# A change to a kernel

A Trainium2 kernel in Tile. Each change is traced through the code before it is run; then its result is given, and at the end why.

## The inputs

From the reference program:

~~~python
D_MODEL = 1024
BATCH = 1
SEQ = 2048
DEPTH = 1
D_MIX = D_MODEL
N_GROUPS = 4
GROUP = D_MIX // N_GROUPS
HEAD_DIM = 64
LRU_BLOCKS = GROUP // HEAD_DIM
LRU_BLOCK_DIM = GROUP // LRU_BLOCKS
LRU_CONV = 4
LRU_C = 8.0
SC_CONV = 3
FOX_HEADS = GROUP // HEAD_DIM
NSA_HEADS = GROUP // HEAD_DIM
CMP_LEN = 32
CMP_STRIDE = 16
CMP_HIDDEN = 128
SLC_BLOCK = 64
SLC_TOPK = 16
WINDOW = 512
Q_BLOCK = 128
REL_BUCKETS = 32
REL_MAX_DIST = 128
D_FF = ((8 * D_MODEL // 3 + 255) // 256) * 256
NEG_INF = -1e30
BIG = 1e30
RMS_EPS = 1e-6
C_LRU_X = 0
C_LRU_G = C_LRU_X + GROUP
C_SC_B = C_LRU_G + GROUP
C_SC_C = C_SC_B + GROUP
C_SC_X = C_SC_C + GROUP
C_FOX_Q = C_SC_X + GROUP
C_FOX_K = C_FOX_Q + GROUP
C_FOX_V = C_FOX_K + GROUP
C_FOX_F = C_FOX_V + GROUP
C_NSA_Q = C_FOX_F + FOX_HEADS
C_NSA_KV = C_NSA_Q + GROUP
C_NSA_G = C_NSA_KV + 6 * HEAD_DIM
N_IN = C_NSA_G + 3 * NSA_HEADS
kernel_name = "hymba_style_hybrid_lru_conv_fox_nsa"
_drawn_inputs = setup_inputs
def setup_inputs(seed: int = 0) -> dict:
    key = jax.random.key(seed)
    ks = jax.random.split(key, 24)
    f32 = jnp.float32
    nl = DEPTH
    def nrm(k, shape, scale):
        return jax.random.normal(k, shape, f32) * scale
    u = jax.random.uniform(ks[7], (nl, GROUP), f32, 0.9, 0.999)
    return {
        'x': jax.random.normal(ks[0], (BATCH, SEQ, D_MODEL), f32),
        'norm_mix': 1.0 + nrm(ks[1], (nl, D_MODEL), 0.02),
        'w_in': nrm(ks[2], (nl, D_MODEL, N_IN), D_MODEL ** -0.5),
        'lru_conv_w': nrm(ks[3], (nl, LRU_CONV, GROUP), LRU_CONV ** -0.5),
        'lru_conv_b': nrm(ks[4], (nl, GROUP), 0.02),
        'lru_w_gates': nrm(ks[5], (nl, 2, LRU_BLOCKS, LRU_BLOCK_DIM, LRU_BLOCK_DIM), LRU_BLOCK_DIM ** -0.5),
        'lru_b_gates': nrm(ks[6], (nl, 2, GROUP), 0.02),
        'lru_lambda': jnp.log(u) - jnp.log1p(-u),
        'sc_conv_w': nrm(ks[8], (nl, SC_CONV, GROUP), SC_CONV ** -0.5),
        'fox_f_bias': 3.0 + nrm(ks[9], (nl, FOX_HEADS), 0.1),
        'fox_qk_norm': 1.0 + nrm(ks[10], (nl, 2, HEAD_DIM), 0.02),
        'nsa_qk_norm': 1.0 + nrm(ks[11], (nl, 4, HEAD_DIM), 0.02),
        'nsa_cmp_pos': nrm(ks[12], (nl, 2, CMP_LEN, HEAD_DIM), 0.1),
        'nsa_cmp_w1': nrm(ks[13], (nl, 2, CMP_LEN, HEAD_DIM, CMP_HIDDEN), (CMP_LEN * HEAD_DIM) ** -0.5),
        'nsa_cmp_w2': nrm(ks[14], (nl, 2, CMP_HIDDEN, HEAD_DIM), CMP_HIDDEN ** -0.5),
        'nsa_gate_bias': nrm(ks[15], (nl, 3 * NSA_HEADS), 0.02),
        'rel_bias': nrm(ks[16], (REL_BUCKETS, NSA_HEADS), 0.2),
        'out_norm': 1.0 + nrm(ks[17], (nl, N_GROUPS, GROUP), 0.02),
        'w_out': nrm(ks[18], (nl, D_MIX, D_MODEL), D_MIX ** -0.5),
        'norm_ffn': 1.0 + nrm(ks[19], (nl, D_MODEL), 0.02),
        'w_gate_up': nrm(ks[20], (nl, D_MODEL, 2 * D_FF), D_MODEL ** -0.5),
        'w_down': nrm(ks[21], (nl, D_FF, D_MODEL), D_FF ** -0.5),
    }
def setup_inputs(seed=0):
    import zlib
    import numpy as np
    out = dict(_drawn_inputs(seed))
    spreads = {}
    factors = {'lru_b_gates': 8.0,
     'fox_f_bias': 39.216,
     'fox_qk_norm': 6.906,
     'nsa_qk_norm': 7.197,
     'nsa_gate_bias': 8.0,
     'out_norm': 3.703,
     'norm_ffn': 5.117,
     'rel_bias': 4.051}
    for name, (base, spread) in spreads.items():
        noise = np.random.default_rng([zlib.crc32(name.encode()), seed]).standard_normal(out[name].shape)
        drawn = base * np.exp(spread * noise) if base else spread * noise
        out[name] = __import__('jax').numpy.asarray(drawn.astype(out[name].dtype))
    for name, factor in factors.items():
        out[name] = (out[name] * factor).astype(out[name].dtype)
    return out
~~~

## The kernel

This version passes the check below. Parts that the changes do not touch are left out, as marked.

~~~python
import itertools
import math
from contextlib import ExitStack
import numpy as np
import concourse.bass as bass
import concourse.tile as tile
from concourse import mybir
from concourse.masks import make_identity
from concourse._compat import with_exitstack
F32 = mybir.dt.float32
F32R = mybir.dt.float32r
AF = mybir.ActivationFunctionType
# ... lines 13 to 15 left out
T = 2048
D = 1024
NT = T // 128
KD = D // 128
G = 256
DFF = 2816
NF = DFF // 128
# ... lines 23 to 31 left out
R_FQ, R_FK, R_NQ, R_KC, R_KSW, R_POS = 46, 47, 48, 49, 50, 51
# ... lines 33 to 58 left out
    def __init__(self, engine, time, key, fn, after=(), take=(), use=(), more=0.0, then=None):
        self.engine, self.time, self.key, self.fn, self.then = engine, time, key, fn, then
# ... lines 61 to 69 left out
class Plan:
# ... lines 71 to 95 left out
    def run(self):
        while True:
            best = None
            for engine, ops in self.cand.items():
                starts = [(t, op) for op in ops for t in (self.start_of(op),) if t is not None]
                if starts:
                    t0 = min(t for t, _ in starts)
                    t, op = min(((t, op) for t, op in starts if t <= t0 + SLACK), key=lambda x: (x[1].key, x[0]))
                    if best is None or t0 < best[0]:
                        best = t0, t, op
            if best is None:
                break
            _, t, op = best
            self.cand[op.engine].remove(op)
            op.start, op.end = t, t + op.time
            self.free[op.engine] = op.end
            self.order.append(op)
            if op.then:
                op.then(op)
            for b in op.take:
                b.ring.taken.append(b)
            for b in op.use:
                b.left -= 1
                b.end = max(b.end, op.end + op.more)
            for n in op.next:
                n.left -= 1
                lag = 0.0 if n.engine == op.engine == "PE" else AFTER.get(op.engine, 0.0) + BEFORE.get(n.engine, 0.0)
                n.ready = max(n.ready, op.end + op.more + lag)
                if n.left == 0:
                    self.cand.setdefault(n.engine, []).append(n)
        assert len(self.order) == self.count, "operations wait for each other"
        for op in sorted(self.order, key=lambda op: op.start):
            op.fn()
# ... lines 129 to 133 left out
def f(ap):
    return ap.bitcast(F32)
@with_exitstack
def kernel_body(ctx, tc, x, norm_mix, w_in, lru_conv_w, lru_conv_b, lru_w_gates, lru_b_gates,
# ... lines 138 to 141 left out
    PE, ACT, DVE, POOL, SP = nc.tensor, nc.scalar, nc.vector, nc.gpsimd, nc.sync
    x2, out2 = x[0], out[0]
    w_in2, w_out2, wgu, wdn = w_in[0], w_out[0], w_gate_up[0], w_down[0]
    const = ctx.enter_context(tc.tile_pool(name="const", bufs=1, reuse_waits="tile"))
    dram = ctx.enter_context(tc.tile_pool(name="dram", bufs=1, space=DRAM))
# ... lines 147 to 151 left out
    xf_d = [dram.tile([7, KD // 2, 128, 512], F32, name=f"xf_d{b}") for b in range(2)]
    hf_d = [[dram.tile([7, 128, 512], F32, name=f"hf_d{b}_{k}") for k in range(NF // 2)] for b in range(2)]
    tw_d = [dram.tile([4, 128, 512], F32, name=f"tw_d{k}") for k in range(NF // 2)]
# ... lines 155 to 162 left out
    held = BC.enter_context(tc.tile_pool(name="held", bufs=1, reuse_waits="tile"))
# ... lines 164 to 173 left out
        PE.matmul(ps, ah, bh, start=start, stop=False)
        PE.matmul(ps, ah, bl, start=False, stop=False)
        PE.matmul(ps, al, bh, start=False, stop=stop)
    def log1p(acc, e, z, s):
        DVE.tensor_scalar(acc, e, 2.0, None, op0=OP.add)
# ... lines 179 to 185 left out
        DVE.scalar_tensor_tensor(acc, acc, 2.0, z, op0=OP.mult, op1=OP.mult)
    def newton(r, ms, tmp):
        DVE.scalar_tensor_tensor(tmp, ms, EPS, r, op0=OP.add, op1=OP.mult)
        DVE.scalar_tensor_tensor(tmp, tmp, -0.5, r, op0=OP.mult, op1=OP.mult)
        DVE.scalar_tensor_tensor(r, tmp, 1.5, r, op0=OP.add, op1=OP.mult)
    def rstd(dst, ssq, tmp, mean):
        DVE.tensor_scalar(ssq, ssq, mean, None, op0=OP.mult)
# ... lines 193 to 195 left out
    with ExitStack() as A:
        xp = A.enter_context(tc.tile_pool(name="xp", bufs=1, reuse_waits="tile"))
        tri = xp.tile([128, 128], F32, name="tri")
        DVE.memset(tri, 1.0)
        POOL.affine_select(tri, tri, pattern=[[1, 128]], compare_op=OP.is_ge, fill=0.0, base=0, channel_multiplier=-1)
        flg = xp.tile([128, NT, 16], F32, name="flg")
        xh, xl = [], []
        for b in range(4):
            xh.append(xp.tile([128, KD, 512], F32R, name=f"xh{b}"))
            xl.append(xp.tile([128, KD, 512], F32R, name=f"xl{b}"))
        wk = A.enter_context(tc.tile_pool(name="wk", bufs=1, reuse_waits="tile"))
        def wload(pool, name, ui):
            raw = pool.tile([128, KD, 128], F32, name="wraw", tag=name, bufs=2)
# ... lines 209 to 223 left out
        with ExitStack() as A1:
            wj = A1.enter_context(tc.tile_pool(name="wj", bufs=1, reuse_waits="tile"))
            s1 = A1.enter_context(tc.tile_pool(name="s1", bufs=1, reuse_waits="tile"))
            xs = A1.enter_context(ExitStack())
            xs_pool = xs.enter_context(tc.tile_pool(name="xs", bufs=4, reuse_waits="tile"))
# ... lines 229 to 231 left out
            xt = {}
            def load_x(i):
                xt[i] = xs_pool.tile([128, D], F32, name="xt")
# ... lines 235 to 242 left out
            def wchunk(g, q):
                raw = s1.tile([128, 2, 512], F32, name="raw", bufs=2)
# ... lines 245 to 296 left out
            def x_block(b):
                step = 1 if b == 0 else 4
# ... lines 299 to 313 left out
            def rows(g, t):
# ... lines 315 to 328 left out
            def qk_done(g, t, z):
# ... lines 330 to 340 left out
                def turn():
# ... lines 342 to 344 left out
                    hl = s1.tile([128, 2, 512], F32R, name="hl", tag="e2", bufs=2)
                    parts = [(0, 256, qgain[:, 0:1]), (256, 512, col(R_FK))] if g == 0 else \
# ... lines 347 to 356 left out
            ws = {}
# ... lines 358 to 387 left out
        wr = A.enter_context(tc.tile_pool(name="wr", bufs=2, reuse_waits="tile"))
        with ExitStack() as A2:
            tm = A2.enter_context(tc.tile_pool(name="tm", bufs=2, reuse_waits="tile"))
# ... lines 391 to 393 left out
            psk = A2.enter_context(tc.tile_pool(name="psk", bufs=1, space=PSUM, reuse_waits="tile"))
# ... lines 395 to 397 left out
            def drain():
                todo = later[:]
                del later[:]
                for fn in todo:
                    fn()
# ... lines 403 to 412 left out
            def y_out(g, c, j, y, sq):
# ... lines 414 to 417 left out
                def sums():
# ... lines 419 to 426 left out
                hl = tm.tile([128, 2, 512], F32R, name="hl")
# ... lines 428 to 457 left out
            def compress():
                for i in range(2):
# ... lines 460 to 464 left out
                    hp = psk.tile([128, 512], F32, name="kps")
# ... lines 466 to 500 left out
            def fox_decay():
# ... lines 502 to 512 left out
                on = t1.tile([128, 128], F32, name="on", tag="hg")
# ... lines 514 to 516 left out
                def sums():
# ... lines 518 to 528 left out
            def lru_setup():
                DVE.memset(wg, 0.0)
                for c in range(2):
                    for g in range(2):
                        for hh in range(2):
                            hs = slice(hh * 64, (hh + 1) * 64)
# ... lines 535 to 563 left out
            def lrux_block(c, zx, j):
# ... lines 565 to 570 left out
                ACT.copy(xr[:, 3:515], zx)
# ... lines 572 to 577 left out
                def fin():
# ... lines 579 to 583 left out
                    it = tm.tile([128, 2, 512], F32, name="it", tag="hl")
# ... lines 585 to 598 left out
                later.append(fin)
            def lrug_block(c, zg, j):
# ... lines 601 to 609 left out
                later.append(fin)
            def scx_block(c, z, j):
                if j == 0:
                    newfull(f"u{c}")
                ACT.copy(full[f"u{c}"][:, j * 512:(j + 1) * 512], z)
            def scc_block(c, z, j):
                tt = tm.tile([128, 516], F32, name="tt", tag="a")
                if j == 0:
                    DVE.memset(tt[:, 0:2], 0.0)
                else:
                    DVE.tensor_copy(tt[:, 0:2], state["tt"][:, 512:514])
                state["tt"] = tt
                js = slice(j * 512, (j + 1) * 512)
                u = full[f"u{c}"][:, js]
                DVE.tensor_mul(tt[:, 2:514], z, u)
                DVE.tensor_scalar(u, tt[:, 2:514], col(R_SCW + 4 + c), None, op0=OP.mult)
                for k in (1, 0):
                    DVE.scalar_tensor_tensor(u, tt[:, k:k + 512], col(R_SCW + 2 * k + c), u, op0=OP.mult,
                                             op1=OP.add)
            def scb_block(c, z, j):
                js = slice(j * 512, (j + 1) * 512)
# ... lines 631 to 635 left out
                later.append(fin)
# ... lines 637 to 647 left out
            wos = [(k, n) for k in range(KD) for n in range(2)]
            raws = {2: wload(wr, "wraw", 2)}
            for ui, j in steps:
                fn, arg = units[ui]
                if fn is scx_block and arg == 0 and j == 0:
                    bias_tables()
                z = proj(ws[ui], j)
# ... lines 655 to 658 left out
                if j == 3:
                    if ui + 2 < len(units):
                        ws[ui + 2] = wsplit(raws.pop(ui + 2), ui + 2)
                    if ui + 3 < len(units):
                        raws[ui + 3] = wload(wr, "wraw", ui + 3)
                if ui > 4 and wos:
                    wo_prep(*wos.pop(0))
                drain()
                fn(arg, z, j)
            drain()
            drain()
# ... lines 670 to 672 left out
    yc = yo.tile([128, NT, 256], F32, name="yc")
    yd = yo.tile([128, NT, 256], F32, name="yd")
    with ExitStack() as B:
# ... lines 676 to 687 left out
        B.enter_context(tc.manual_schedule(engines={mybir.EngineType.PE, mybir.EngineType.Activation,
                                                    mybir.EngineType.DVE, mybir.EngineType.Pool,
                                                    mybir.EngineType.SP}))
# ... lines 691 to 696 left out
        def buf(name):
# ... lines 698 to 719 left out
        POOL.affine_select(cf, cf, pattern=[[-1, 128]], compare_op=OP.is_ge, fill=BIG, base=0, channel_multiplier=1)
        POOL.tensor_copy(cm, cf)
        POOL.tensor_copy(identr, ident)
        def tables():
# ... lines 724 to 744 left out
            for engine, key, time, fn in (("Pool", 0, 2.2, base), ("SP", 1, 2.0, load), ("Pool", 4, 2.2, skewed),
                                          ("Pool", 5, 0.5, blocks)):
                op = add(engine, time, key, fn, after=[op] if op else [], more=3.0 if fn is load else 0.0)
            return op
        tabop = tables()
        class Load:
            def __init__(self, name, key, shape, pool, tag, parts, seconds):
                self.buf = buf(name)
                def fn():
                    self.tile = pool.tile(shape, F32R, name=tag, tag=tag)
                    for dst, src in parts(f(self.tile)):
                        SP.dma_start(dst, src)
                self.op = add("SP", 0.5, key, fn, take=[self.buf], more=seconds)
        def load_k(ft, half, key):
            hs = slice(half * 64, (half + 1) * 64)
            return Load("k", key, [128, T], kk, "k",
                        lambda k: [(k[0:64], qk_d[ft, 0, hs, :]), (k[64:128], qk_d[ft, 1, hs, :])], 4.0)
        def load_v(i, key):
            return Load("v", key, [128, NT, 128], kv, "v",
                        lambda v: [(v, v_d[i].rearrange("(t p) d -> p t d", p=128))], 5.0)
        def load_q(ft, half, b, n, key, name="q", pool=qp, tag="q"):
            hs = slice(half * 64, (half + 1) * 64)
            src = qk_d[ft][:, hs, b * n:(b + 1) * n].rearrange("a p t -> p a t")
            return Load(name, key, [128, 2, n], pool, tag, lambda q: [(q[0:64], src), (q[64:128], src)], 4.0)
        def split(key, tp, turn, tpb, sel):
            phb, plb, pfb = buf("ph"), buf("pl"), buf("pf")
            def new(x, dt=F32R):
                tp[x] = pq.tile([128, 2, 256], dt, name=x, tag=x, bufs=NPF if x == "pf" else NPH)
            def first():
                x = "ph" if tp["way"] == 0 else "pf"
                new(x, F32 if tp["way"] else F32R)
                for ix, _ in sel:
                    ACT.copy(tp[x][ix], tp["tp"][ix])
                if tp["way"] == 2:
                    new("ph")
                    ACT.copy(tp["ph"], tp["tp"])
            def second():
                if tp["way"] == 1:
                    new("ph")
                    DVE.tensor_copy(tp["ph"], tp["pf"])
                elif tp["way"] == 0:
                    new("pl")
                    for ix, _ in sel:
                        DVE.tensor_sub(tp["pl"][ix], tp["tp"][ix], f(tp["ph"][ix]))
            def third():
                if tp["way"]:
                    new("pl")
                    POOL.tensor_sub(tp["pl"], tp["pf"], f(tp["ph"]))
            a = add("Activation", sum(0.05 + 0.00083 * n for _, n in sel), key, first, take=[pfb], use=[tpb], after=[turn])
            d = add("DVE", 0.34, key, second, take=[phb], use=[pfb, tpb], after=[a])
            p = add("Pool", 1.23, key, third, take=[plb], use=[pfb, phb], after=[d])
            def choose(op):
                d.time = sum(0.07 + 0.00104 * n for _, n in sel)
                ways = [dict(Activation=a.time, DVE=d.time)]
                if len(sel) == 1 and sel[0][1] == 512 and plan.pool < POOLED:
                    ways += [dict(Activation=a.time, DVE=0.34), dict(Activation=2 * a.time)]
# ... lines 801 to 817 left out
        def to_rows(key, c, oc, o, ob_in, last, r, y, new, rop, before):
            obb, tpb, tb = buf("ob"), buf("tp"), buf("t")
            def copy():
                c["ob"] = sm.tile([128, 256], F32, name="ob", tag="ob", bufs=4)
                ACT.copy(c["ob"], oc[o])
# ... lines 823 to 833 left out
            def fold():
                t = c["t"]
                if new:
# ... lines 837 to 840 left out
            def choose(op):
                way["act"] = plan.best(op, [dict(DVE=0.34), dict(Activation=0.34)])
                if way["act"]:
                    d.engine = "Activation"
            way = {}
            a = add("Activation", 0.27, key, copy, take=[obb], use=[ob_in], after=[last])
            p = add("PE", 0.22, key, turn, take=[tpb], use=[obb], after=[a], then=choose)
            d = add("DVE", 0.34, key + 1, scale, take=[tb], use=[tpb], after=[p, rop])
            return add("Pool", 0.42 if new else 0.94, key + 1, fold, use=[tb], after=[d] + before)
# ... lines 850 to 852 left out
        def add_unit(u, s0):
# ... lines 854 to 859 left out
            for a in range(2):
# ... lines 861 to 863 left out
                pads.append(pad)
                if u["near"] and w == 5:
                    parts = [(0, 3), (3, 2)]
                else:
                    cuts = sorted({0, w} | set(range(4 - pad, w, 4)))
                    parts = [(p, x - p) for p, x in zip(cuts, cuts[1:])]
                order += [(n, a, p, pw, w) for n, (p, pw) in enumerate(parts)]
                for x in range(0, w + pad, 8):
                    P[a][x // 8] = buf("P")
                if u["sel"] and qt >= 8:
# ... lines 874 to 878 left out
                    bb = buf("bt")
                    prev["bt"] = [add("Pool", 1.23, lead - 1, both, take=[bb],
                                      after=[tabop, selop[qt]] + prev["bt"])]
                    summed.append((bb, prev["bt"][0]))
            lastT = [None, None]
            for n, a, p, pw, w in sorted(order):
# ... lines 885 to 890 left out
                Sb = buf("S")
                def score(a=a, qt=qt, b0=b0, pw=pw, m=m, more=more, n=n):
                    S = c["S", a, n] = pss.tile([128, 512], F32, name="S", tag="S")
                    qs = slice((qt % 4) * 128, (qt % 4) * 128 + 128)
# ... lines 895 to 912 left out
                S = add("PE", 0.107 * (max(m, 2) + len(more)), lead + n * 0.01, score, take=[Sb],
                        use=[u["k"].buf, u["q"].buf],
# ... lines 915 to 923 left out
                if p + pw == w:
                    for x in P[a]:
# ... lines 926 to 932 left out
                        exps[a][x] = add("Activation", exp_time(c1 - c0), s0 - ELEAD + 0.1 * x, expo, use=[P[a][x]],
                                         after=[lastT[a]])
            def recip():
                r = c["r"] = sm.tile([128, 2], F32, name="r", tag="r")
                DVE.reciprocal(r, c["sum"][:, 0])
                if u["gate"] is not None:
                    DVE.tensor_mul(r, r, gates[:, q0:q0 + 2, u["gate"]])
            def sums():
# ... lines 941 to 944 left out
            if len(allx) > 2:
                allx = [add("Pool", 0.15 * (len(allx) - 2), s0, sums, after=allx)]
# ... lines 947 to 949 left out
            rop = add("DVE", 0.1 if u["gate"] is None else 0.35, s0 + len(groups) - 1, recip, after=allx)
            ob = buf("o")
            for gi, g in enumerate(groups):
                s = s0 + gi
                tpb = buf("tp")
                cells = [(si, a, sl[a] - los[a] + pads[a]) for si, sl in enumerate(g) for a in range(2) if sl[a] is not None]
# ... lines 956 to 961 left out
                used = sorted({(a, kt // 8) for _, a, kt in cells})
                runs = []
                for si, sl in enumerate(g):
                    if sl[0] == sl[1]:
                        runs.append((si, sl[0], slice(0, 256)))
                    else:
                        runs += [(si, sl[a], slice(a * 128, (a + 1) * 128)) for a in range(2) if sl[a] is not None]
                A = slice(None)
                if len(g) == 2 and g[1][0] is not None:
                    sel = [((A, A, A), 512)]
                else:
                    sel = [((A, si, A), 256) if sl[0] is not None else ((A, si, slice(128, 256)), 128)
                           for si, sl in enumerate(g)]
                last = gi == len(groups) - 1
                def pv(runs=runs, tp=tp, gi=gi, last=last):
                    if gi == 0:
                        c["o"] = obank[:, next(turns) % 2]
                    todo = [(si, kt, cs, x) for si, kt, cs in runs for x in ("ph", "pl")]
                    for i, (si, kt, cs, x) in enumerate(todo):
                        PE.matmul(c["o"][:, cs], u["v"].tile[:, kt, :], tp[x][:, si, cs], start=gi == 0 and i == 0,
# ... lines 982 to 985 left out
                phb, plb, done = split(s, tp, tr, tpb, sel)
                prev["pv"] = [add("PE", 0.214 * len(runs), s - 0.5, pv,
                                  take=[] if gi else [ob], use=[u["v"].buf, phb, plb] + ([ob] if gi else []),
                                  after=done + [u["v"].op] + prev["pv"])]
            to_rows(s, c, c, "o", ob, prev["pv"][0], lambda: c["r"], u["y"][:, q0:q0 + 2, h * 64:(h + 1) * 64], u["new"],
                    rop, [] if u["new"] else [yops[u["pair"], h]])
# ... lines 992 to 995 left out
        def fox_units(s):
            for h in range(4):
# ... lines 998 to 1002 left out
                for g in range(4):
                    tpb = buf("tp")
                    cb.append(buf(("c", g)))
# ... lines 1006 to 1011 left out
                    def copy(g=g, crow=crow):
                        ACT.copy(crow[g], crow["tp", g])
                    key = s - LEAD - 4 + g
                    p = add("PE", 0.434, key, turn, take=[tpb, cb[-1]])
                    cops.append(add("Activation", 0.48, key, copy, use=[tpb, cb[-1]], after=[p]))
                for p in range(8):
                    if p and p % 2 == 0:
                        q = load_q(h // 2, h % 2, p // 2, 512, s - LEAD - 12)
                    u = dict(pair=p, lo=lambda qt: 0, q=q, k=k, v=v, h=h, y=yc, new=True, gate=None, near=False, sel=False,
# ... lines 1021 to 1032 left out
        def nsa_units(s):
# ... lines 1034 to 1036 left out
            for early in (True, False):
                for h in range(4):
                    for p in range(8) if early else range(4, 8):
                        if p % 2 == 0:
                            q = load_q(4 + h // 2, h % 2, p // 2, 512, s - LEAD - 12)
                        if (p < 4) == early:
                            u = dict(pair=p, lo=lambda qt: 0, q=q, k=ks, v=vs, h=h, y=yd, new=False, gate=4 + h,
# ... lines 1044 to 1048 left out
                        if early:
                            u = dict(pair=p, lo=lambda qt: max(qt - 4, 0), q=q, k=kw, v=vw, h=h, y=yd, new=False,
                                     gate=8 + h, near=True, sel=False,
# ... lines 1052 to 1056 left out
        def add_cmp(p, s):
            q0 = 2 * p
            qs = [load_q(4 + h // 2, h % 2, p, 256, s - 10, ("qc", h), cp, f"qc{h}") for h in range(4)]
            Pb = buf("Pc")
# ... lines 1061 to 1063 left out
            for a in range(2):
                for g in range(2):
                    Sb = buf("S")
                    def score(a=a, g=g):
                        if a == g == 0:
                            for n in ("sums", "rr", "rg", "mn", "th"):
# ... lines 1070 to 1083 left out
                    def expo(a=a, g=g):
                        for h in (2 * g, 2 * g + 1):
                            P = c["P"][:, a, h]
                            ACT.activation(P, P, AF.Exp, bias=c["mn"][:, a, h:h + 1], scale=-1.0,
                                           accum_out=c["sums"][:, a, h:h + 1])
                    key = s + 2 * a + g
                    S = add("PE", 0.43, key, score, take=[Sb], use=[qs[2 * g].buf, qs[2 * g + 1].buf],
# ... lines 1091 to 1095 left out
                    exps.append(add("Activation", 0.77, key, expo, use=[Pb], after=[b]))
            def norm():
                DVE.tensor_scalar(c["rr"], c["sums"], TINY, None, op0=OP.max)
                DVE.reciprocal(c["rr"], c["rr"])
                DVE.tensor_mul(c["rg"], c["rr"], gates[:, q0:q0 + 2, 0:4])
                if p >= 4:
                    DVE.tensor_scalar(c["th"], c["sums"], TINY, None, op0=OP.mult)
            rop = add("DVE", 0.7, s + 6, norm, after=exps)
            for g in range(2):
                tpb = buf("tp")
# ... lines 1106 to 1112 left out
                phb, plb, done = split(s + 8 + 3 * g, tp, tr, tpb, [((slice(None),) * 3, 512)])
                for i in range(2):
                    h = 2 * g + i
                    ob = buf("tp")
# ... lines 1117 to 1125 left out
            for a in range(2):
                pb = buf("ps")
                prevop = None
                for h in range(4):
# ... lines 1130 to 1141 left out
                    tb = buf("tm")
                    prevop = add("DVE", 0.2, key, keep, take=[tb], use=[Pb], after=[rop] + ([prevop] if h else []))
                    prevop = add("Pool", 0.45, key, weigh, take=[pb] if h == 0 else [], use=[tb, Pb], after=[prevop])
                    if h:
                        prevop = add("Pool", 0.42, key, gather, use=[tb, pb], after=[prevop])
                selop[q0 + a] = add("DVE", 2.5, s + 16 + 2 * a, lambda a=a: select(q0 + a, c["ps", a]), use=[pb],
                                    after=[prevop])
        def select(qt, ps):
            v = [ps[:, i:i + 125:4] for i in range(5)]
            a = cp.tile([128, 32], F32, name="sa")
            b = cp.tile([128, 32], F32, name="sb", tag="sb")
            DVE.tensor_add(a, v[1], v[2])
            DVE.tensor_add(a, a, v[3])
            DVE.tensor_add(b, v[0], v[4])
            DVE.tensor_scalar(b, b, 16.0, None, op0=OP.mult)
            DVE.scalar_tensor_tensor(a, a, 32.0, b, op0=OP.mult, op1=OP.add)
            w = slice(31 - 2 * qt, 63 - 2 * qt)
            DVE.tensor_max(a, a, sf[:, w])
            DVE.tensor_tensor(a, a, sc[:, w], op=OP.min)
            DVE.memset(a[:, 0:1], BIG)
            m = cp.tile([128, 2, 8], F32, name="m8", tag="m8")
            DVE.max(m[:, 0], a)
            DVE.match_replace(b, m[:, 0], a, -3e38)
            DVE.max(m[:, 1], b)
            DVE.match_replace(a, m[:, 1], b, -3e38)
            DVE.tensor_scalar(selm[:, qt - 8], a, -2e38, BIG, op0=OP.is_gt, op1=OP.mult)
        s0 = 0
        for p in range(8):
            add_cmp(p, 14 + SIDE * p)
        nsa_units(fox_units(0))
        plan.run()
        if stop == "B":
            return dict(yc=yc, yd=yd, selm=selm)
    HK = KD // 2
    HT = T // 2
# ... lines 1177 to 1183 stand in the diff
    def x_factor(half, i, x, pool, tag, bufs):
        parts = []
        for k in (0, 2):
            raw = pool.tile([128, 2, 512], F32, name="xraw", tag=tag, bufs=bufs)
            SP.dma_start(raw, xf_d[half][i, k:k + 2].rearrange("k p t -> p k t"))
            parts.append(raw)
        yield
        for k, raw in zip((0, 2), parts):
            ACT.copy(x[0][:, k:k + 2], raw)
            DVE.tensor_sub(x[1][:, k:k + 2], raw, f(x[0][:, k:k + 2]))
        yield
    def to_factors(t, xo, y, s, sub):
        half, j = t // 8, t % 4
        to = xf_d[half][:, :, :, j * 128:(j + 1) * 128]
        def store(i, n, src):
            SP.dma_start(to[i:i + n].rearrange("c k p t -> p (c k) t"), src)
        if t // 4 % 2 == 0:
            store(A11, 2, xo)
            return
        SP.dma_start(y, to[A11:A11 + 2].rearrange("c k p t -> p (c k) t"))
        s1, s2 = s[:, 0:HK], s[:, HK:KD]
        sub.tensor_add(s1, xo[:, 0:HK], xo[:, HK:KD])
        store(A22, 1, xo[:, HK:KD])
        sub.tensor_sub(s2, s1, y[:, 0:HK])
        store(S1, 2, s)
        sub.tensor_sub(xo[:, 0:HK], y[:, 0:HK], xo[:, 0:HK])
        store(S3, 1, xo[:, 0:HK])
        sub.tensor_sub(y[:, HK:KD], y[:, HK:KD], s2)
        store(S4, 1, y[:, HK:KD])
    with ExitStack() as C:
        w0 = C.enter_context(tc.tile_pool(name="w0", bufs=1, reuse_waits="tile"))
        mp = C.enter_context(tc.tile_pool(name="mp", bufs=2, reuse_waits="tile"))
        xc = C.enter_context(tc.tile_pool(name="xc", bufs=3, reuse_waits="tile"))
# ... lines 1217 to 1220 left out
        def load_w(pool, n):
            ws = []
            for a in range(2):
                ws.append(pool.tile([128, KD, 512], F32R, name=f"wo{a}"))
            for k in range(0, KD, 4):
                for a in range(2):
                    SP.dma_start(f(ws[a][:, k:k + 4]),
                                 wo_d[n, a, k * 128:(k + 4) * 128].rearrange("(k p) c -> p k c", p=128))
            return ws
        def mixed(t):
            ts = slice(t * 128, (t + 1) * 128)
            m = [mp.tile([128, KD, 128], F32R, name=f"m{a}") for a in "hl"]
            for a in range(2):
                SP.dma_start(f(m[a][:, 0:4]), m_d[:, a, :, ts].rearrange("k p t -> p k t"))
            m.append(xc.tile([128, D], F32, name="xt2"))
# ... lines 1236 to 1244 left out
            for k in range(4, KD):
# ... lines 1246 to 1249 left out
        def wout(t, m):
            xt = m[2]
            for n in range(2):
                ns = slice(n * 512, (n + 1) * 512)
                for g in range(4):
# ... lines 1255 to 1257 left out
                    DVE.scalar_tensor_tensor(xt[:, ns], px, ssg[:, t, g, 2:3], xt[:, ns], op0=OP.mult, op1=OP.add)
            SP.dma_start(x1_d[t * 128:(t + 1) * 128, :], xt)
        def norm(t, xt):
            junk = xc.tile([128, D], F32, name="junkx", bufs=1)
            ACT.activation(junk, xt, AF.Square, accum_out=ssx[:, t, 0:1])
            rstd(ssx[:, t, 2:3], ssx[:, t, 0:1], ssx[:, t, 1:2], 1.0 / D)
        def flip(t, xt):
            xo = xc.tile([128, KD, 128], F32, name="xo", bufs=2)
            for k in range(KD):
                if k % 4 == 0:
                    tp = psn.tile([128, 4, 128], F32, name="xp")
                PE.transpose(tp[:, k % 4], xt[:, k * 128:(k + 1) * 128], ident)
                if k % 4 == 3:
                    for i in range(k - 3, k + 1):
                        ACT.activation(xo[:, i], tp[:, i % 4], AF.Copy, scale=col(R_FFN + i))
            y = s = None
            if t // 4 % 2:
                y = xc.tile([128, KD, 128], F32, name="xy", bufs=1)
                s = xc.tile([128, KD, 128], F32, name="xsum", bufs=1)
            to_factors(t, xo, y, s, POOL)
        wo = [load_w(w0, 0)]
        nxt = mixed(0)
        wo.append(load_w(w1, 1))
        x0 = {i: x_tiles(xda, i) for i in EARLY}
        todo = [x_factor(0, i, x0[i], xc, "xraw", 2) for i in EARLY]
        m = None
        for t in range(NT):
            old, m = m if t < NT - 1 else None, nxt
            if t + 1 < NT:
                nxt = mixed(t + 1)
            if old:
                ACT.activation(old[2], old[2], AF.Copy, scale=ssx[:, t - 1, 2:3])
            wout(t, m)
            if old:
                flip(t - 1, old[2])
            if t + 1 < NT:
                norm(t, m[2])
            if t >= 9 and todo:
                try:
                    next(todo[0])
                except StopIteration:
                    todo.pop(0)
                    if todo:
                        next(todo[0])
        for g in todo:
            for _ in g:
                pass
    BC.close()
    if stop == "C":
        return dict(x1=x1_d)
# ... lines 1308 to 1370 stand in the diff
            def product(p, w, a, first):
                for k in range(HK):
                    wh, wl = (v[:, k] for v in ws[w])
                    xh, xl = x[a][0][:, k], x[a][1][:, k]
                    PE.matmul(p, wh, xh, start=first and k == 0, stop=False, skip_group_check=True)
                    PE.matmul(p, wl, xh, start=False, stop=False, skip_group_check=True)
                    PE.matmul(p, wh, xl, start=False, stop=k == HK - 1, skip_group_check=True)
            def bank():
                return psg.tile([128, 512], F32, name="gu")
# ... lines 1380 to 1426 stand in the diff
            if t == NT - 1:
                ACT.activation(xo, xt, AF.Square, accum_out=ssx[:, t, 0:1])
# ... lines 1429 to 1435 stand in the diff
                    k = k0 + i
                    PE.transpose(tp[:, i * 128:(i + 1) * 128], xt[:, k * 128:(k + 1) * 128], ident)
# ... lines 1438 to 1446 stand in the diff
                    next(todo[0])
                    return
                except StopIteration:
                    todo.pop(0)
        def drain(todo):
            while todo:
                run(todo)
        seq = [(b, s, a) for b in range(2) for s in range(NSET) for a in range(2)]
        raws, gu = {}, {}
# ... lines 1456 to 1480 stand in the diff
            if n + 1 < len(seq):
                gu[seq[n + 1]] = {}
                preps.append(prep_gu(raws.pop(seq[n + 1]), gu[seq[n + 1]]))
# ... lines 1484 to 1500 stand in the diff
        br = Ex.enter_context(tc.tile_pool(name="br", bufs=8, reuse_waits="tile"))
        bh = Ex.enter_context(tc.tile_pool(name="bh", bufs=NSET + 4, reuse_waits="tile"))
        up = Ex.enter_context(tc.tile_pool(name="up", bufs=1, reuse_waits="tile"))
        xq = Ex.enter_context(tc.tile_pool(name="xq", bufs=2, reuse_waits="tile"))
        psd = Ex.enter_context(tc.tile_pool(name="psd", bufs=1, space=PSUM, reuse_waits="tile"))
        def block(c, n):
# ... lines 1507 to 1514 stand in the diff
            araw[i, b, k] = ar.tile([128, 512], F32, name="araw")
            SP.dma_start(araw[i, b, k], hf_d[b][k][prods[i][0]])
        def split_a(i, b, k):
            raw = araw.pop((i, b, k))
            t = [ah.tile([128, 512], F32R, name=f"a{x}") for x in "hl"]
            ACT.copy(t[0], raw)
            DVE.tensor_sub(t[1], raw, f(t[0]))
            asplit[i, b, k] = t
        def load_b(i, k):
            braw[i, k] = br.tile([128, 512], F32, name="braw")
            SP.dma_start(braw[i, k], prods[i][1](k))
        def split_b(i, k):
            raw = braw.pop((i, k))
            t = [bh.tile([128, 512], F32R, name=f"b{x}") for x in "hl"]
            ACT.copy(t[0], raw)
            POOL.tensor_sub(t[1], raw, f(t[0]))
            bsplit[i, k] = t
        def rows_of(b, r, j):
            r0 = b * HT + r * 512 + j * 128
            return slice(r0, r0 + 128)
        def finish(b, r, n, ps, t, js=range(4)):
            ns = slice(n * 512, (n + 1) * 512)
            if js.start == 0:
                out_t[b] = xq.tile([128, 4, 512], F32, name="xq")
                for j in range(4):
                    SP.dma_start(out_t[b][:, j], x1_d[rows_of(b, r, j), ns])
            for j in js:
                x = out_t[b][:, j]
                if t is not None:
# ... lines 1544 to 1550 left out
        for k in range(NSET):
# ... lines 1552 to 1556 left out
        for n, (i, b, k) in enumerate(flat):
# ... lines 1558 to 1561 left out
            if i == 0 and b == 0:
                if k + 8 < NSET:
                    load_b(0, k + 8)
                if k + 4 < NSET:
                    split_b(0, k + 4)
            if i < 6:
                if b == 0 and k >= 3:
                    load_b(i + 1, k - 3)
                if b == 1:
                    if k + 8 < NSET:
# ... lines 1572 to 1575 left out
            a, w = asplit.pop((i, b, k)), bsplit[i, k]
            for j in range(4):
                ts = slice(j * 128, (j + 1) * 128)
                first, stop_ = k == 0 and i not in (1, 6), k == NSET - 1
# ... lines 1580 to 1583 left out
            if k < NSET - 1:
                continue
            if i == 0:
                u[b] = up.tile([128, 4, 512], F32, name=f"u{b}")
                for j in range(4):
                    ACT.copy(u[b][:, j], ps[b][j])
# ... lines 1590 to 1608 left out
def kernel(**inputs):
# ... lines 1610 to 1616 left out
    for name in _INS:
        a = _np.ascontiguousarray(inputs[name])
        arrays[f"in_{name}_dram"] = a
        args.append(nc.dram_tensor(f"in_{name}_dram", a.shape, _mybir.dt.from_np(a.dtype), kind="ExternalInput").ap())
    for i, (shape, dtype) in enumerate(_OUTS):
        dt = _mybir.dt.from_np(_np.dtype(dtype))
        args.append(nc.dram_tensor(f"out_{i}_dram", shape, dt, kind="ExternalOutput").ap())
# ... lines 1624 to 1628 left out
~~~

## The check

Each version is built for the chip and then run in the instruction-level simulator with its race detector on. The run must end, and the outputs must be finite and agree with the reference within bounds. A version can fail by a data race, a semaphore race, a deadlock, NaN or inf, wrong values, a read of memory that it has not written, or a refusal by the build. The simulator fills memory that was never written with NaN and refuses most reads of bytes that still belong to an earlier tile. Tile gives a tile its slot at its first write; tiles of one tag take their slots in the order in which the code first writes them, while other ready work may be reordered; a deadlock over slots is found when the kernel is built. The race detector takes semaphore waits and drains, with what follows from them, as order. Queue order serves between TensorE's matmuls and transposes, except in the row-tile case below; on another engine it does not order a compute instruction's write after an earlier compute instruction's read, whatever the distance. It also counts as data races, when nothing orders them, two engines on one PSUM bank and 32-partition quadrant, reads included; two matmuls from different row tiles of one tiling mode into one bank and quadrant; and two Pool instructions in which different Q7 cores both read or both write the same 16 partitions, the cores being counted from each operand's start partition. A wait on an engine's compute instruction covers its earlier compute instructions. Most reads of SBUF or PSUM bytes last written under another tensor's name are refused, padding included.

## Change 1, to the kernel above

~~~diff
--- before.py
+++ after.py
@@ -1177,7 +1177,7 @@
     NSET = NF // 2
     A11, A12, A22, S1, S2, S3, S4 = range(7)
     EARLY = (A11, S2, S1)
-    LATE = (S3, A12, A22, S4)
+    LATE = (S3, A12, S4, A22)
     xda = ctx.enter_context(tc.tile_pool(name="xda", bufs=1, side="right", reuse_waits="tile"))
     def x_tiles(pool, i):
         return [pool.tile([128, HK, 512], F32R, name=f"x{a}{i}") for a in "hl"]
@@ -1308,63 +1308,75 @@
     with ExitStack() as Dx:
         rw = Dx.enter_context(tc.tile_pool(name="rw", bufs=1, reuse_waits="tile"))
         gw = Dx.enter_context(tc.tile_pool(name="gw", bufs=10, reuse_waits="tile"))
+        sd = Dx.enter_context(tc.tile_pool(name="sd", bufs=2, reuse_waits="tile"))
         xdb = Dx.enter_context(tc.tile_pool(name="xdb", bufs=1, reuse_waits="tile"))
-        hp = Dx.enter_context(tc.tile_pool(name="hp", bufs=2, reuse_waits="tile"))
+        hp = Dx.enter_context(tc.tile_pool(name="hp", bufs=3, reuse_waits="tile"))
         psg = Dx.enter_context(tc.tile_pool(name="psg", bufs=7, space=PSUM, reuse_waits="tile"))
         pst = Dx.enter_context(tc.tile_pool(name="pst3", bufs=1, space=PSUM, reuse_waits="tile"))
-        def raw_tile(name):
-            return rw.tile([128, 1024], F32, name=name, tag="raw", bufs=4)
+        Dx.enter_context(tc.manual_schedule(engines={mybir.EngineType.PE, mybir.EngineType.Activation,
+                                                     mybir.EngineType.DVE, mybir.EngineType.Pool,
+                                                     mybir.EngineType.SP}))
+        tts = [rw.tile([128, 2, HK, 128], F32, name="tt") for _ in range(1)]
         def load_gu(s, a):
             c0 = a * DFF + s * 256
             raws = []
             for c in range(2):
-                raw = raw_tile("guraw").rearrange("p (k c) -> p k c", k=HK)
+                raw = rw.tile([128, HK, 256], F32, name="guraw", bufs=4)
                 SP.dma_start(raw, wgu[c * 512:(c + 1) * 512, c0:c0 + 256].rearrange("(k p) c -> p k c", p=128))
                 raws.append(raw)
             return raws
         def split(src, sub):
-            g = [gw.tile([128, HK, 128], F32R, name=f"g{a}") for a in "hl"]
-            ACT.copy(g[0], src)
-            sub.tensor_sub(g[1], src, f(g[0]))
-            return g
+            g = gw.tile([128, 2, HK, 128], F32R, name="g")
+            ACT.copy(g[:, 0], src)
+            sub.tensor_sub(g[:, 1], src, f(g[:, 0]))
+            return g[:, 0], g[:, 1]
         def prep_gu(raws, ws):
             b11, b12, b21, b22 = raws[0][:, :, :128], raws[0][:, :, 128:], raws[1][:, :, :128], raws[1][:, :, 128:]
-            tt = rw.tile([128, 2, HK, 128], F32, name="tt", tag="tt", bufs=1)
+            tt = tts[0]
             ws["B11"] = split(b11, POOL)
             DVE.tensor_sub(tt[:, 0], b12, b11)
             DVE.tensor_sub(tt[:, 1], b22, tt[:, 0])
             yield
-            ws["T2"] = split(tt[:, 1], POOL)
-            yield
-            ws["T1"] = split(tt[:, 0], POOL)
+            ws["T2"] = split(tt[:, 1], DVE)
+            yield
+            ws["T1"] = split(tt[:, 0], DVE)
+            yield
             DVE.tensor_sub(b12, b22, b12)
-            yield
-            ws["T3"] = split(b12, POOL)
+            ws["T3"] = split(b12, DVE)
             yield
             ws["B21"] = split(b21, POOL)
-            DVE.tensor_sub(b21, b21, tt[:, 1])
-            yield
-            ws["T4"] = split(b21, DVE)
-            yield
+            yield
+            DVE.tensor_sub(tt[:, 0], b21, tt[:, 1])
             ws["B22"] = split(b22, POOL)
             yield
+            ws["T4"] = split(tt[:, 0], DVE)
+            yield
         def prep_tw(k):
-            raws = []
-            for c in range(2):
-                raw = raw_tile("dnraw")
-                SP.dma_start(raw, wdn[(2 * k + c) * 128:(2 * k + c + 1) * 128, :])
-                raws.append(raw)
-            yield
-            b11, b12, b21, b22 = [r[:, n * 512:(n + 1) * 512] for r in raws for n in range(2)]
-            tt = rw.tile([128, 2, 512], F32, name="ttd", tag="tt", bufs=1)
-            POOL.tensor_sub(tt[:, 0], b12, b11)
-            POOL.tensor_sub(tt[:, 1], b22, tt[:, 0])
-            SP.dma_start(tw_d[k][0:2].rearrange("i p c -> p i c"), tt)
-            yield
-            POOL.tensor_sub(b12, b22, b12)
-            POOL.tensor_sub(b21, b21, tt[:, 1])
-            SP.dma_start(tw_d[k][2], b12)
-            SP.dma_start(tw_d[k][3], b21)
+            for n in range(2):
+                cs = slice(n * 256, n * 256 + 256)
+                raw = sd.tile([128, 2, 2, 256], F32, name="dnraw", tag="side")
+                for c in range(2):
+                    SP.dma_start(raw[:, c], wdn[(2 * k + c) * 128:(2 * k + c + 1) * 128, :].rearrange(
+                        "p (n c) -> p n c", n=2)[:, :, cs])
+                yield
+                b11, b12, b21, b22 = raw[:, 0, 0], raw[:, 0, 1], raw[:, 1, 0], raw[:, 1, 1]
+                POOL.tensor_sub(b11, b12, b11)
+                POOL.tensor_sub(b12, b22, b12)
+                yield
+                POOL.tensor_sub(b22, b22, b11)
+                POOL.tensor_sub(b21, b21, b22)
+                yield
+                SP.dma_start(tw_d[k][:, :, cs].rearrange("i p c -> p i c"), raw.rearrange("p c n i -> p (c n) i"))
+        def x_parts(half, i, x):
+            parts = []
+            for k in (0, 2):
+                raw = sd.tile([128, 2, 512], F32, name="xraw", tag="side")
+                SP.dma_start(raw, xf_d[half][i, k:k + 2].rearrange("k p t -> p k t"))
+                parts.append(raw)
+            yield
+            for k, raw, sub in zip((0, 2), parts, (DVE, POOL)):
+                ACT.copy(x[0][:, k:k + 2], raw)
+                sub.tensor_sub(x[1][:, k:k + 2], raw, f(x[0][:, k:k + 2]))
             yield
         def gate_up(x, ws, gate, step):
             ev = hp.tile([128, 4, 512], F32, name="gate" if gate is None else "up", tag="ev")
@@ -1380,47 +1392,60 @@
             p1 = bank()
             product(p1, "B11", A11, True)
             ACT.copy(ev[:, 0], p1)
-            step(A11)
+            step(0)
             p6 = bank()
             product(p6, "T2", S2, True)
             DVE.tensor_add(ev[:, 1], p6, ev[:, 0])
-            step(S2)
+            step(1)
             p5 = bank()
             product(p5, "T1", S1, True)
             ACT.copy(ev[:, 3], p5)
-            step(S1)
+            step(2)
             p7 = bank()
             product(p7, "T3", S3, True)
             DVE.tensor_add(ev[:, 2], p7, ev[:, 1])
-            step(S3)
+            step(3)
             product(p1, "B21", A12, False)
             if gate is None:
                 ACT.activation(ev[:, 0], p1, AF.Silu)
+            else:
+                DVE.tensor_mul(gate[:, 0], p1, gate[:, 0])
             DVE.tensor_add(ev[:, 3], ev[:, 2], ev[:, 3])
-            step(A12)
+            if gate is not None:
+                DVE.tensor_mul(gate[:, 3], gate[:, 3], ev[:, 3])
+            step(4)
+            product(p5, "B22", S4, False)
+            DVE.tensor_add(ev[:, 2], p5, ev[:, 1])
+            if gate is None:
+                ACT.activation(ev[:, 2:], ev[:, 2:], AF.Silu)
+            else:
+                DVE.tensor_mul(gate[:, 2], gate[:, 2], ev[:, 2])
+            step(5)
             product(p7, "T4", A22, False)
-            DVE.tensor_add(ev[:, 2], p7, ev[:, 1])
-            step(A22)
-            product(p5, "B22", S4, False)
-            DVE.tensor_add(ev[:, 1], p5, ev[:, 1])
+            DVE.tensor_add(ev[:, 1], p7, ev[:, 1])
             if gate is None:
-                ACT.activation(ev[:, 1:], ev[:, 1:], AF.Silu)
-                step(S4)
-                return ev
-            hs = hp.tile([128, 7, 512], F32, name="hs", tag="hs", bufs=1)
-            DVE.tensor_mul(hs[:, A11], p1, gate[:, 0])
-            DVE.tensor_mul(hs[:, A12], gate[:, 1], ev[:, 1])
-            DVE.tensor_mul(gate[:, 2], gate[:, 2], ev[:, 2])
-            DVE.tensor_mul(hs[:, A22], gate[:, 3], ev[:, 3])
-            DVE.tensor_add(hs[:, S1], gate[:, 2], hs[:, A22])
-            DVE.tensor_sub(hs[:, S2], hs[:, S1], hs[:, A11])
-            DVE.tensor_sub(hs[:, S3], hs[:, A11], gate[:, 2])
-            DVE.tensor_sub(hs[:, S4], hs[:, A12], hs[:, S2])
-            step(S4)
-            return hs
+                ACT.activation(ev[:, 1], ev[:, 1], AF.Silu)
+            else:
+                DVE.tensor_mul(gate[:, 1], gate[:, 1], ev[:, 1])
+            step(6)
+            return ev
+        def hidden(b, s, h, t):
+            yield
+            DVE.tensor_add(t[:, 0], h[:, 1], h[:, 3])
+            DVE.tensor_sub(t[:, 1], t[:, 0], h[:, 0])
+            yield
+            DVE.tensor_sub(t[:, 2], h[:, 0], h[:, 1])
+            DVE.tensor_sub(t[:, 3], h[:, 2], t[:, 1])
+            yield
+            yield
+            to = hf_d[b][s]
+            SP.dma_start(to[A11], h[:, 0])
+            SP.dma_start(to[A12:A22 + 1].rearrange("i p t -> p i t"), h[:, 2:4])
+            SP.dma_start(to[S1:S4 + 1].rearrange("i p t -> p i t"), t)
+            yield
         def last_rows(t):
-            buf = hp.tile([128, 3, 1024], F32, name="rows", tag="hs", bufs=1)
-            xt, xo, y = [buf[:, i] for i in range(3)]
+            buf = hp.tile([128, 2, 1024], F32, name="rows", tag="ev")
+            xt, xo = buf[:, 0], buf[:, 1]
             SP.dma_start(xt, x1_d[t * 128:(t + 1) * 128, :])
             yield
             yield
@@ -1429,7 +1454,7 @@
                 rstd(ssx[:, t, 2:3], ssx[:, t, 0:1], ssx[:, t, 1:2], 1.0 / D)
             ACT.activation(xt, xt, AF.Copy, scale=ssx[:, t, 2:3])
             yield
-            xo, y, s = [b.rearrange("p (k t) -> p k t", t=128) for b in (xo, y, xt)]
+            xo, s = [b.rearrange("p (k t) -> p k t", t=128) for b in (xo, xt)]
             for k0 in (0, 4):
                 tp = pst.tile([128, 512], F32, name="tpl")
                 for i in range(4):
@@ -1438,9 +1463,8 @@
                 for i in range(4):
                     ACT.activation(xo[:, k0 + i], tp[:, i * 128:(i + 1) * 128], AF.Copy, scale=col(R_FFN + k0 + i))
                 yield
-            to_factors(t, xo, y, s, POOL)
-            yield
-        preps, side = [], []
+            to_factors(t, xo, sd.tile([128, KD, 128], F32, name="xy", tag="side"), s, POOL)
+            yield
         def run(todo):
             while todo:
                 try:
@@ -1456,25 +1480,29 @@
         for q in seq[:2]:
             raws[q] = load_gu(*q[1:])
         gu[seq[0]] = {}
-        preps.append(prep_gu(raws.pop(seq[0]), gu[seq[0]]))
+        preps, side, late, sums = [prep_gu(raws.pop(seq[0]), gu[seq[0]])], [], [], []
         drain(preps)
         x = dict(x0)
         for i in LATE:
             x[i] = x_tiles(xdb, i)
-            side.append(x_factor(0, i, x[i], rw, "raw", 4))
-        run(side)
+            late.append(x_parts(0, i, x[i]))
+        run(late)
+        run(late)
         new = {}
         for n, q in enumerate(seq):
             b, s, a = q
             last = b == 0 and s == NSET - 1 and a == 1
-            def step(i):
+            def step(j):
+                run(sums)
                 run(preps)
                 run(side)
                 if n == 0:
-                    run(side)
+                    run(late)
+                    run(late)
                 if last:
+                    i = (A11, S2, S1, S3, A12, S4, A22)[j]
                     new[i] = x_tiles(xda if i in EARLY else xdb, i)
-                    for _ in x_factor(1, i, new[i], rw, "raw", 4):
+                    for _ in x_parts(1, i, new[i]):
                         pass
             if n + 2 < len(seq):
                 raws[seq[n + 2]] = load_gu(*seq[n + 2][1:])
@@ -1484,17 +1512,20 @@
             if b == 0 and a == 0:
                 if s in (1, 2):
                     side.append(last_rows(NT - 3 + s))
-            if b == 0 and a == 1:
+            if b == 0 and a == 1 and s < NSET - 1:
                 side.append(prep_tw(s))
+            if b == 1 and s == 2 and a == 0:
+                side.append(prep_tw(NSET - 1))
             if a == 0:
                 gate = gate_up(x, gu.pop(q), None, step)
             else:
-                hs = gate_up(x, gu.pop(q), gate, step)
-                SP.dma_start(hf_d[b][s].rearrange("i p t -> p i t"), hs)
+                sums.append(hidden(b, s, gate, gate_up(x, gu.pop(q), gate, step)))
             drain(preps)
             drain(side)
+            drain(late)
             if last:
                 x = new
+        drain(sums)
     with ExitStack() as Ex:
         ar = Ex.enter_context(tc.tile_pool(name="ar", bufs=6, reuse_waits="tile"))
         ah = Ex.enter_context(tc.tile_pool(name="ah", bufs=4, reuse_waits="tile"))
@@ -1507,8 +1538,8 @@
             return lambda k: wdn[(2 * k + c) * 128:(2 * k + c + 1) * 128, n * 512:(n + 1) * 512]
         def total(i):
             return lambda k: tw_d[k][i]
-        prods = [(A11, block(0, 0)), (A12, block(1, 0)), (S2, total(1)), (S1, total(0)), (S4, block(1, 1)),
-                 (S3, total(2)), (A22, total(3))]
+        prods = [(A11, block(0, 0)), (A12, block(1, 0)), (S2, total(3)), (S1, total(0)), (S4, block(1, 1)),
+                 (S3, total(1)), (A22, total(2))]
         flat = [(i, b, k) for i in range(7) for b in range(2) for k in range(NSET)]
         araw, asplit, braw, bsplit = {}, {}, {}, {}
         def load_a(i, b, k):
~~~

### Trace

1. The hunks, in the diff's order.
 - `LATE`: S4 now comes before A22.
 - Pools: `sd` is new (bufs=2, tag "side"), `hp` goes from 2 to 3 bufs, and `tc.manual_schedule` covers all five engines. The tag "raw" becomes `guraw` (4), and `tt` becomes one tile for the whole phase.
 - `split`: one tile `g` [128,2,4,128] in place of two.
 - `prep_gu`: T4 is built in `tt[:, 0]`, and the order is B22 before T4.
 - `prep_tw`: it works in place in "side" tiles, half columns at a time, with one store per half.
 - `x_parts` replaces `x_factor` in this phase.
 - `gate_up`: products 5 and 6 are swapped, the multiplies go into `gate`, and `hs` disappears.
 - `hidden`: a deferred generator that stores to `hf_d`.
 - `last_rows`: its buffer moves from tag "hs" to tag "ev", and `y` comes from `sd`.
 - Main loop: `late` and `sums` lists, `prep_tw(10)` moved to b=1, s=2, a=0, and `drain(sums)` at the end.
 - `prods`: the `total` indices change.

2. Algebra of `prep_tw`. `b11 = b12-b11` is T1, `b12 = b22-b12` is T3, `b22 = b22-b11` is T2, and `b21 = b21-b22` is T4. Flattening (c n) gives T1, T3, T4, T2 at indices 0 to 3. The reads are S2 `total(3)`=T2, S1 `total(0)`=T1, S3 `total(1)`=T3, A22 `total(2)`=T4, so they agree. Shapes are [128,4,256] on both sides of the store. k = 0 to 9 run at b=0, a=1, and k = 10 runs at b=1, s=2. All are drained before `Ex` opens.

3. Algebra of `gate_up` and `hidden`. B22·S4 used to land in quarter 1 and T4·A22 in quarter 2; the two are now exchanged. The old sums were S1=h2+h3, S2=S1-h0, S3=h0-h2, S4=h1-S2. With 1 and 2 exchanged they are `h[:,1]+h[:,3]`, `t0-h0`, `h0-h1`, `h2-t1`, as written. The store sends `h[:, 2:4]` to A12 and A22, and `t` to S1..S4. Does an overwrite lose `ev[:, 1]`? `ev[:, 2] = p5 + ev[:, 1]` is traced before `ev[:, 1] = p7 + ev[:, 1]`, so it does not.

4. `prep_gu` and `gw`. Allocation is one `g` per step: B11, T2, T1, T3, B21, B22, T4. Seven are live when an iteration begins. After product j one has had its last read, and step j adds one, so seven of ten slots are used. `tt[:, 0]` is rewritten for T4 at the sixth step, after the T1 split has read it in the third; the access to one tile carries that dependence.

5. `guraw`. At n the two tiles of seq[n+1] are held and two of seq[n+2] are loaded, while those of seq[n] were finished by the previous `drain(preps)`. Four slots suffice.

6. `sd`. Each `x_parts` takes both slots and finishes reading them on its second `next`. Before the loop `run(late)` twice completes S3. In n=0 two runs per step complete A12, S4 and A22 at steps 0, 1 and 2, before products 4, 5 and 6. In the last half-0 iteration no `prep_tw` is queued (`s < NSET - 1`), so the ring is free for `x_parts(1, ...)`.

7. Space. Old: raw 16 + tt 4 + gw 40 + hp (16+14) = 90 KiB. New: guraw 16 + tt 4 + gw 40 + sd 8 + hp 24 = 92 KiB. The x tiles take 48 + 64 = 112 KiB. That is 94208 + 114688 = 208896 bytes against about 212,800, leaving about 3,900 for the standing pools. The known needs (an identity of 512, small statistics and columns) come to under 2 KiB. The remaining allocations are left out, so no refusal can be shown.

8. The ring "ev", three slots, in code order under in-order queues. Question: is every fourth first write preceded by the last access of the tile it replaces?
 - n=0 (0,0,0): gate0 takes slot 0.
 - n=1 (0,0,1): up0 takes slot 1. At its end `sums.append(hidden(b, s, gate, ...))` holds gate0 and up0. Nothing in the loop drains `sums`.
 - n=2 (0,1,0): `side.append(last_rows(14))`, and `side` was emptied by the previous `drain(side)`. In `gate_up` the line `ACT.copy(ev[:, 0], p1)` gives gate1 slot 2. Then `step(0)` runs.

9. Inside that `step(0)`: `run(sums)` reaches only the opening bare `yield` of `hidden`. `run(preps)` does B11. `run(side)` makes the first `next` of `last_rows`, which creates `buf` with tag "ev" and traces `SP.dma_start(xt, x1_d[...])`, its first write. This is the fourth tile of the ring, and gate0, up0 and gate1 hold all three slots. Can gate0 or up0 be released earlier? `hidden` reads and writes them at step 1 (`t[:, 0]`, `t[:, 1]`) and step 2 (`t[:, 2]`, `t[:, 3]`), idles at step 3, and stores at step 4 with `SP.dma_start(to[A11], h[:, 0])` and the two stores after it. Those stores are on SP, behind the load. gate1 is worse, since it is read until the next iteration's multiplies.

10. Can the scheduler lift the stores above the load? The new `tc.manual_schedule(engines={... SP})` names SP as well as DVE, so SP follows the traced order. The load waits for a slot, the slot waits for the stores, and the stores stand behind the load on SP. This cycle depends on no timing. Formerly `last_rows` used the tag "hs", one slot, whose earlier user was stored by a line already traced in the previous iteration; that separation has gone.

11. Without `last_rows` the ring is sound. At s+1, a=0, gate(s+1) is the third tile; `hidden` finishes its stores at step 4; and the up tile at a=1 is first written afterwards. The miscount is thus confined to s=1 and s=2 of b=0, where the extra tile is requested at step 0.

12. PSUM: four banks per `gate_up` of seven, p1, p5 and p7 each taking two products. The second of each uses `first=False`, and between the two the code only reads the bank, as before. Nothing there fails earlier.

13. Weighing. The arithmetic, the `gw`, `guraw` and `sd` rings and the `tw_d` order hold. Space is tight but not shown to fail. The "ev" ring needs a fourth slot at n=2 whose release lies later on the same SP queue, a certain cycle that the build should report as a deadlock over slots. The forecast is a deadlock.

Verdict before the run: it deadlocks (chance of passing: 5 in 100).

### Result

The version deadlocked.

~~~text
DeadlockException: Deadlock detected!
Tile rows_17798 (needed by I-17799, InstDMACopy from kernel.py::1449) is waiting for a slot of tag 'ev' of pool 'hp' (bufs=3); all of that tag's slots are held by gate_17481, gate_17778, up_17633.
If the tiles on a line above must be live at the same time, raise bufs= for their tag or give some of them another tag.
  line 1655, in kernel: with _tile.TileContext(nc) as tc:
~~~

## Trying a fix

Steps 8 to 10 found it: rows_17798 is the tile of last_rows, and gate_17481, up_17633 and gate_17778 fill the three slots of "ev". At a == 1 the stores of hidden are already traced, so one slot is free; a fourth buffer would exceed step 7's space.

~~~diff
--- before.py
+++ after.py
@@ -1510,5 +1510,5 @@
                 gu[seq[n + 1]] = {}
                 preps.append(prep_gu(raws.pop(seq[n + 1]), gu[seq[n + 1]]))
-            if b == 0 and a == 0:
+            if b == 0 and a == 1:
                 if s in (1, 2):
                     side.append(last_rows(NT - 3 + s))
~~~

In n=3 and n=5 the gate and up tiles hold two slots and the rows tile takes the third, freed by stores traced at step 4 before. drain(side) traces its last access before the next gate is written. prep_tw now queues behind last_rows, but the side list is serial, so the two slots of sd suffice. No space is added. The risk is a fault that the deadlock hid, such as one in a left-out line. Chance of passing: 85 in 100.

The patched version passed the check.

The run confirms that three slots of "ev" suffice and that the build and the race detector accept the new place; the patched version was not run on a chip. The patch cures the fault and keeps the ring, the schedule and `hidden`. It gives up an interleaving: `last_rows` uses six steps of its pass, so `prep_tw(1)` and `prep_tw(2)` run almost wholly in `drain(side)`. The try's words that `drain(side)` traces the last access of the rows tile are not exact: `to_factors` makes that access on the sixth `next` of `last_rows`, which is step 5 of the same pass. It still comes before the next gate is written.

## Why change 1 failed

For each first write in a shared ring, the last access of the tile whose slot it takes must not stand behind that write, either on the same queue or through anything that the access waits for. When all the queues involved follow the traced order, a last access traced earlier meets this; one traced later on the same queue, as the SP stores of `hidden` were behind the load of `last_rows`, does not. The rule comes from slots being given at the first write and from the new `manual_schedule`, which names SP. Before the change, the tag "hs" had one slot, and its earlier user was stored in the previous iteration.

On a chip. The build stops while the instructions are being ordered, so no program exists and nothing reaches a chip.

The trace in hindsight. The forecast was right, and by the real cause. Steps 9 and 10 decided it.

One phrase in step 9 is short: gate1 is "read until the next iteration's multiplies". Those multiplies also rewrite it, the second `hidden` then reads it, and its stores come at step 4 of n=4. That strengthens the finding.

Step 7 rests on left-out allocations for "under 2 KiB". Its sums recount to 208896 bytes with about 3,900 left, and the patched version keeps these pools, so the space doubt is settled. The reordered products, the new `tw_d` order, the `sd` ring and the PSUM reuse in steps 2 to 6 and 12 also stand in the patched version, though no run tested any of them alone.

To carry over. When a buffer moves to a shared tag, or the last uses of that tag's tiles are deferred, count the live tiles at each new tile's first write. With a manual schedule, also check that no access which must release a slot stands behind that write on the same queue, directly or through what it waits for.
